# A change to a kernel

A Trainium2 kernel in Tile for eight cores. Each change is traced through the code before it is run; then its result is given, and at the end why.

## The inputs

From the reference program:

~~~python
D_MODEL = 1024
BATCH = 1
SEQ = 256
DEPTH = 1
DEC_BATCH = 1
DEC_SEQ = 512
PAST_LEN = 128
HEAD_DIM = 64
A_GROUPS = 4
A_WIDTH = A_GROUPS * HEAD_DIM
CHUNK = 128
B_HEADS = 4
B_WIDTH = B_HEADS * 2 * HEAD_DIM
C_HEADS = 4
C_WIDTH = C_HEADS * HEAD_DIM
MIX_WIDTH = A_WIDTH + B_WIDTH + C_WIDTH
IN_WIDTH = 2 * A_WIDTH + 3 * B_WIDTH + 3 * C_WIDTH
GRID_W = 64
NA_ROWS_MAX = 8
NA_COLS = 16
RPB_ROWS = 2 * NA_ROWS_MAX - 1
RPB_COLS = 2 * NA_COLS - 1
D_FF = ((8 * D_MODEL // 3 + 255) // 256) * 256
DEEPNORM_ALPHA = (2 * DEPTH) ** 0.25
DEEPNORM_BETA = (8 * DEPTH) ** -0.25
LN_EPS = 1e-5
Q_BLOCK = 128
kernel_name = 'hybrid_gmlp_diffattn_natten_encoder'
_first_inputs = setup_float32
_narrow_inputs = setup_float32
~~~

The reference program's inputs, by name, type and shape, before any split over the cores:

~~~text
x_prompt: bfloat16 [1, 256, 1024]
x_sample: bfloat16 [1, 512, 1024]
w_in: bfloat16 [1, 1024, 2816]
w_out: bfloat16 [1, 1024, 1024]
a_ln_g: bfloat16 [1, 256]
a_ln_b: bfloat16 [1, 256]
a_w_s: bfloat16 [1, 4, 128, 128]
a_b_s: bfloat16 [1, 4, 128]
b_lambda_q1: bfloat16 [1, 64]
b_lambda_k1: bfloat16 [1, 64]
b_lambda_q2: bfloat16 [1, 64]
b_lambda_k2: bfloat16 [1, 64]
b_subln_g: bfloat16 [1, 128]
c_rpb: bfloat16 [1, 4, 15, 31]
w_gate: bfloat16 [1, 1024, 2816]
w_up: bfloat16 [1, 1024, 2816]
w_down: bfloat16 [1, 2816, 1024]
ln_g: bfloat16 [1, 2, 1024]
ln_b: bfloat16 [1, 2, 1024]
~~~

## The kernel

This version passes the check below.

~~~python
import numpy as np
from concourse import mybir
import concourse.bass as bass
from concourse.libnrt import PhysicalAddress, get_dma_mask_from_physical, logical_to_physical_core_id
NARMS = 128
NCONST = 200
BF = mybir.dt.bfloat16
F32 = mybir.dt.float32
U32 = mybir.dt.uint32
I32 = mybir.dt.int32
NWARM = 5
ACT = mybir.ActivationFunctionType
ALU = mybir.AluOpType
HG = ("core_b", "hbm")
ALPHA = 2.0 ** 0.25
EPS = 1e-5
def input_shard_spec():
    return {
        "x_prompt": (None, "core_a", None),
        "x_sample": (None, "core_a", None),
        "w_gate": (None, None, HG),
        "w_up": (None, None, HG),
        "a_ln_g": (None, HG),
        "a_ln_b": (None, HG),
        "a_w_s": (None, HG, None, None),
        "a_b_s": (None, HG, None),
        "c_rpb": (None, HG, None, None),
    }
def const_table():
    p = np.arange(128)
    q = p % 64
    st = np.clip(q - 8, 0, 48)[:, None]
    k = np.arange(64)[None, :]
    tab = np.zeros((8, 128, NCONST), np.float32)
    tab[:, :, 0:64] = np.where((k >= st) & (k < st + 16), 0.0, -1e30)
    tab[:, :, 64:192] = 8.0 * np.eye(128)[::-1]
    for r in range(8):
        s, h = r // 4, r % 4
        f = -8.0 * 2.0 ** (-2.0 * (h + 1))
        tab[r, :, 192:197] = [-f, f, f * (2 * s - 1), 256 * f, 128 * f]
    return tab
def split_mask(src, dsts):
    free = 0xFFFF
    per = 16 // len(dsts)
    res = {}
    masks = [get_dma_mask_from_physical(src, d) for d in dsts]
    for i in sorted(range(len(dsts)), key=lambda i: bin(masks[i]).count("1")):
        mine = [e for e in range(16) if (masks[i] & free) >> e & 1][:per]
        m = sum(1 << e for e in mine)
        free &= ~m
        res[i] = m
    return [res[i] for i in range(len(dsts))]
def gather_masks(src, dst, n):
    m = get_dma_mask_from_physical(src, dst)
    es = [e for e in range(16) if m >> e & 1]
    return [sum(1 << e for e in es[i::n]) for i in range(n)]
def kernel(tc, ins, outs):
    nc = tc.nc
    pool_e = nc.gpsimd
    SYNC = mybir.DependencyInfo(mybir.DependencyClass.Sync, mybir.DependencyReason.DATA)
    NOSYNC = mybir.DependencyInfo(mybir.DependencyClass.NoSync, mybir.DependencyReason.DATA)
    class InOrder:
        def __init__(self, eng):
            self.eng, self.last = eng, None
        def __getattr__(self, name):
            fn = getattr(self.eng, name)
            def call(*a, **k):
                r = fn(*a, **k)
                ins = getattr(r, "ins", None)
                if ins is not None:
                    if self.last is not None:
                        tc.add_manual_dep(ins, self.last.name, NOSYNC)
                    self.last = ins
                return r
            return call
    sp, act, dve, pe = InOrder(nc.sync), InOrder(nc.scalar), InOrder(nc.vector), InOrder(nc.tensor)
    const_d = nc.inline_tensor(const_table())
    scr = nc.dram_tensor("rpb_scr", [3, 384], BF)
    with tc.sbuf_pool(name="sb", bufs=1) as pool, tc.psum_pool(name="pp", bufs=8) as pp:
        def T(shape, dt, name):
            return pool.tile(shape, dt, name=name, tag=name)
        def PS(dt=F32):
            return pp.tile([128, 512 if dt == F32 else 1024], dt, name="ps", tag="ps")
        x = T([128, 3, 1024], BF, "x")
        wi = T([128, 8, 704], BF, "wi")
        rrow = T([1, 3, 384], BF, "rrow")
        ws = T([128, 128], BF, "ws")
        brow = T([5, 128], BF, "brow")
        lrow = T([33, 128], BF, "lrow")
        gab = T([128, 2, 64], BF, "gab")
        cst = T([128, 192], F32, "cst")
        slo = T([128, 5], F32, "slo")
        trev = T([128, 3, 6, 64], BF, "trev")
        rp = ins["c_rpb"][0]
        xs_d = ins["x_sample"][0].rearrange("(a p) f -> p a f", p=128)
        warm = T([128, 512], BF, "warm")
        dve.memset(warm[:].bitcast(U32), 0)
        dve.memset(rrow[:].bitcast(U32), 0)
        dve.memset(brow[:], 0.0)
        i0 = T([128, 384], F32, "i0")
        pool_e.iota(i0[:], pattern=[[-1, 384]], base=128, channel_multiplier=1, allow_small_or_imprecise_dtypes=True)
        sp.dma_start(out=x[:, 0, :], in_=ins["x_prompt"][0])
        act.dma_start(out=x[:, 1, :], in_=xs_d[:, 0])
        act.dma_start(out=x[:, 2, :], in_=xs_d[:, 1])
        act.preload_act_table(ACT.Gelu_apprx_tanh)
        pid = nc.sync.partition_id()
        hh = pid % 4
        win = ins["w_in"][0].rearrange("(k p) f -> p k f", p=128)
        pida = nc.scalar.partition_id()
        ssa = pida // 4
        def wload(o, off, n):
            return sp.dma_start(out=wi[:, :, o:o + n], in_=win[:, :, bass.ds(hh * n + off, n)])
        CA, CKB, CQK, CV, CQB = 0, 128, 256, 384, 576
        wload(CKB, 1024, 128)
        wload(CQK, 2048, 64)
        act.dma_start(out=slo[:], in_=const_d[bass.ds(pida, 1), :, 192:197].rearrange("a p f -> (a p) f"))
        act.dma_start(out=rrow[:, 0, 64:64 + 217], in_=rp[0:1, 4:11, :].rearrange("a d c -> a (d c)"))
        act.dma_start(out=rrow[:, 1, 64:64 + 217].rearrange("a (d c) -> a d c", d=7), in_=rp[0:1, bass.ds((1 - ssa) * 8, 7), :])
        act.dma_start(out=rrow[:, 2, 64:64 + 93].rearrange("a (d c) -> a d c", d=3), in_=rp[0:1, bass.ds((2 - ssa) * 4, 3), :])
        wload(CQK + 64, 2304, 64)
        wload(CA, 0, 64)
        wload(CA + 64, 256, 64)
        wload(CQB, 512, 128)
        lam_names = ["b_lambda_q1", "b_lambda_k1", "b_lambda_q2", "b_lambda_k2"]
        for i, nm_ in enumerate(lam_names[:2]):
            sp.dma_start(out=brow[i:i + 1, 0:64], in_=ins[nm_][:])
        def late_loads():
            act.dma_start(out=scr[:].rearrange("w f -> (w f)").rearrange("(a f) -> a f", a=1), in_=rrow[:].rearrange("a w f -> a (w f)"))
        def later_loads(ev):
            d = wload(CV, 1536, 128)
            tc.add_manual_dep(d.ins, ev.ins.name, SYNC)
            wload(CV + 128, 2560, 64)
            for i, nm_ in enumerate(lam_names):
                if i > 1:
                    sp.dma_start(out=brow[i:i + 1, 0:64], in_=ins[nm_][:])
            sp.dma_start(out=brow[4:5, :], in_=ins["a_b_s"][0])
            sp.dma_start(out=cst[:], in_=const_d[bass.ds(pid, 1), :, 0:192].rearrange("a p f -> (a p) f"))
            for i, nm_ in enumerate(["a_ln_g", "a_ln_b"]):
                sp.dma_start(out=gab[:, i, :], in_=bass.AP(ins[nm_][:].tensor, offset=ins[nm_][:].offset, ap=[[0, 128], [1, 64]]))
            for w in range(3):
                for qb in range(2):
                    sp.dma_start(out=trev[64 * qb:64 * qb + 64, w], in_=bass.AP(scr[:].tensor, offset=w * 384 + 16 + 31 * qb, ap=[[1, 64], [31, 6], [1, 64]]))
            sp.dma_start(out=ws[:], in_=ins["a_w_s"][0, 0])
            sp.dma_start(out=lrow[32:33, :], in_=ins["b_subln_g"][:])
            sp.dma_start(out=lrow[0:16, :], in_=ins["ln_g"][0].rearrange("n (k p) -> (n k) p", p=128))
            sp.dma_start(out=lrow[16:32, :], in_=ins["ln_b"][0].rearrange("n (k p) -> (n k) p", p=128))
            load_bulk(13)
        wo = T([128, 2, 4, 1024], BF, "wo")
        wo_d = ins["w_out"][0]
        wgu = T([128, 8, 1408], BF, "wgu")
        wg_d = ins["w_gate"][0].rearrange("(k p) f -> p k f", p=128)
        wu_d = ins["w_up"][0].rearrange("(k p) f -> p k f", p=128)
        wd = T([128, 22, 1024], BF, "wd")
        wd_d = ins["w_down"][0].rearrange("(r f) d -> r f d", r=4)
        bulk = []
        for r in range(0, 4, 2):
            bulk.append((wo[0:64, 1, r:r + 2], wo_d[768 + 64 * r:896 + 64 * r].rearrange("(r p) d -> p r d", p=64)))
            bulk.append((wo[64:128, 1, r:r + 2], wo_d[64 * r:64 * r + 128].rearrange("(r p) d -> p r d", p=64)))
        for r in range(4):
            bulk.append((wo[:, 0, r], wo_d[256 + 128 * r:384 + 128 * r]))
        for k in range(8):
            bulk.append((wgu[:, k, 0:704], wg_d[:, k]))
        for k in range(8):
            bulk.append((wgu[:, k, 768:1408], wu_d[:, k, 0:640]))
            if k % 4 == 3:
                bulk.append((wgu[:, k - 3:k + 1, 704:768], wu_d[:, k - 3:k + 1, 640:704]))
        for m in range(5):
            for r in range(4):
                for c in range(2):
                    bulk.append((wd[:, 4 * m + r, 512 * c:512 * c + 512], wd_d[r, 128 * m:128 * m + 128, 512 * c:512 * c + 512]))
        for r in range(4):
            bulk.append((wd[64 * (r & 1):64 * (r & 1) + 64, 20 + r // 2, :], wd_d[r, 640:704, :]))
        def load_bulk(n, ev=None):
            for _ in range(n):
                o_, i_ = bulk.pop(0)
                d = sp.dma_start(out=o_, in_=i_)
                if ev is not None:
                    tc.add_manual_dep(d.ins, ev.ins.name, SYNC)
                    ev = None
        fin = T([128, 6, 1024], BF, "fin")
        pool_e.memset(fin[:].bitcast(U32), 0)
        kvp = T([128, 384], BF, "kBp")
        kcp = T([64, 384], BF, "kCp")
        vp = T([128, 3, 192], BF, "vp")
        stR = T([128, 4, 6], F32, "stR")
        mR = T([128, 2, 4, 96], BF, "mR")
        x1R = [T([128, 4, n, 96], BF, f"x1R{c}") for c, n in enumerate((2, 3, 3))]
        rsR = T([128, 4, 96], F32, "rsR")
        hR = [T([128, 4, 2, 96], BF, f"hR{i}") for i in range(2)]
        hR4 = T([128, 4, 96], BF, "hR4")
        hR5 = T([128, 2, 96], BF, "hR5")
        pidg = pool_e.partition_id()
        hg = pidg % 4
        pswarm = PS()
        for i in range(NWARM):
            pe.matmul(pswarm[:], lhsT=warm[:, 0:128], rhs=warm[:], start=True, stop=True)
        ident = T([128, 128], BF, "ident")
        dve.tensor_scalar(out=ident[:], in0=i0[:, 128:256], scalar1=0.0, scalar2=None, op0=ALU.is_equal)
        onesk = T([128, 128], BF, "onesk")
        dve.memset(onesk[:], 1.0 / 1024)
        ones1 = T([128, 128], BF, "ones1")
        dve.memset(ones1[:], 1.0 / 128)
        onesb = T([128, 128], BF, "onesb")
        dve.memset(onesb[:], 1.0)
        onesf = T([64, 128], F32, "onesf")
        dve.memset(onesf[:], 1.0)
        eps = T([128, 1], F32, "eps")
        dve.memset(eps[:], EPS)
        shared = [kvp[:], kcp[:], vp[:], stR[:], mR[:], x1R[0][:], x1R[1][:], x1R[2][:], rsR[:], hR[0][:], hR[1][:], hR4[:], hR5[:], fin[:]]
        with tc.collective(replica_groups=[list(range(8))], shared_outs=shared, sems=17) as cc:
            sk, skc, sv, sst, smc, smb, sx1a, sx1b, sx1c, srs, sh0, sh1, sh2, *sf = cc.sems
            def arms():
                for arm in tc.SwitchCoreId([mybir.EngineType.Pool], n=NARMS):
                    me = arm.logical % 8
                    base = arm.logical - me
                    yield me, [logical_to_physical_core_id(base + r, arm.node_id_4, trn_type="TRN2") for r in range(8)]
            def send(me, ph, lst, sem, masks=None):
                ms = masks or split_mask(ph[me], [ph[r] for r, _, _ in lst])
                tr = []
                for (r, dst, src), m in zip(lst, ms):
                    pa = PhysicalAddress.from_phys(ph[r])
                    tr.append(bass.RemoteDMATransfer(dma_engine_mask=m, srcs=[src], dsts=[bass.Dst(dst, rid=pa.rid, pnc=pa.pnc, write_sem=sem.sem)]))
                cc.remote_dma_fused(tr)
            xT = T([128, 8, 384], BF, "xT")
            for t in range(3):
                ps = PS(BF)
                for k in range(8):
                    pe.transpose(ps[:, k * 128:k * 128 + 128], x[:, t, k * 128:k * 128 + 128], ident[:])
                v = ps[:].rearrange("p (k n) -> p k n", k=8)
                dve.tensor_copy(out=xT[:, 0:4, t * 128:t * 128 + 128], in_=v[:, 0:4, :])
                act.copy(out=xT[:, 4:8, t * 128:t * 128 + 128], in_=v[:, 4:8, :])
            late_loads()
            ali = T([128, 1408], F32, "ali")
            dve.tensor_scalar(out=ali[:, 0:384], in0=i0[:], scalar1=slo[:, 0:1], scalar2=None, op0=ALU.mult)
            dve.tensor_scalar(out=ali[:, 384:768], in0=i0[:], scalar1=slo[:, 2:3], scalar2=slo[:, 3:4], op0=ALU.mult, op1=ALU.add)
            dve.scalar_tensor_tensor(out=ali[:, 0:384], in0=i0[:], scalar=slo[:, 1:2], in1=ali[:, 0:384], op0=ALU.mult, op1=ALU.min)
            dve.tensor_scalar(out=ali[:, 768:896], in0=i0[:, 128:256], scalar1=slo[:, 2:3], scalar2=slo[:, 4:5], op0=ALU.mult, op1=ALU.add)
            def proj(col, n=128):
                ps = PS()
                for k in range(8):
                    pe.matmul(ps[:n, 0:384], lhsT=wi[:, k, col:col + n], rhs=xT[:, k, :], start=k == 0, stop=k == 7)
                return ps
            kB = T([128, 384], BF, "kB")
            ps = proj(CKB)
            later_loads(dve.tensor_copy(out=kB[:], in_=ps[:, 0:384]))
            qC = T([64, 384], BF, "qC")
            kC = T([64, 384], BF, "kC")
            ps = proj(CQK)
            act.copy(out=kC[:], in_=ps[64:128, 0:384])
            dve.tensor_copy(out=qC[:], in_=ps[0:64, 0:384])
            xres = T([128, 8, 96], BF, "xres")
            pool_e.tensor_copy(out=xres[:], in_=xT[:, :, bass.ds(hg * 96, 96)])
            u = T([128, 3, 64], F32, "u")
            vg = T([128, 3, 64], F32, "vg")
            st = T([128, 6], F32, "st")
            junk = T([128, 64], F32, "junk")
            psA = PS()
            for t in range(3):
                for k in range(8):
                    pe.matmul(psA[:, t * 128:t * 128 + 128], lhsT=xT[:, k, t * 128:t * 128 + 128], rhs=wi[:, k, CA:CA + 128], start=k == 0, stop=k == 7)
            for t in range(3):
                act.activation(out=vg[:, t, :], in_=psA[:, t * 128 + 64:t * 128 + 128], func=ACT.Gelu_apprx_tanh, accum_out=st[:, t:t + 1])
                dve.tensor_tensor_reduce(out=junk[:], in0=vg[:, t, :], in1=vg[:, t, :], scale=1.0, scalar=0.0, op0=ALU.mult, op1=ALU.add, accum_out=st[:, 3 + t:4 + t])
            act.activation(out=u[:], in_=psA[:, 0:384].rearrange("p (t c) -> p t c", t=3)[:, :, 0:64], func=ACT.Gelu_apprx_tanh)
            for me, ph in arms():
                g = me & 4
                send(me, ph, [(me ^ 4, kvp[:], kB[:])], sk)
                send(me, ph, [(me ^ 4, kcp[:], kC[:])], skc)
                send(me, ph, [(g + r, stR[:, me & 3, :], st[:]) for r in range(4)], sst)
            cc.wait_inc(sk, 8, acquire=[kvp[:]])
            cc.wait_inc(skc, 8, acquire=[kcp[:]])
            cc.wait_inc(sst, 16, acquire=[stR[:]])
            act.preload_act_table(ACT.Exp)
            flip = T([128, 128], BF, "flip")
            pool_e.tensor_copy(out=flip[:], in_=cst[:, 64:192])
            maskb = T([128, 64], BF, "maskb")
            pool_e.tensor_copy(out=maskb[:], in_=cst[:, 0:64])
            zero = T([128, 1], F32, "zero")
            dve.memset(zero[:], 0.0)
            qB = T([128, 384], BF, "qB")
            ps = proj(CQB)
            dve.tensor_copy(out=qB[:], in_=ps[:, 0:384])
            vO = T([128, 3, 192], BF, "vO")
            psO = {}
            sb = [T([128, 512], F32, f"sb{i}") for i in range(3)]
            nsb = [0]
            pr = [T([128, 256 if i < 3 else 512], BF, f"pr{i}") for i in range(9)]
            aT = [T([128, 256 if i < 2 else 512], BF, f"aT{i}") for i in range(6)]
            dg = [T([128, 128], BF, f"dg{i}") for i in range(9)]
            nm = T([128, 9], F32, "nm")
            rs = T([128, 9], F32, "rs")
            rc = T([128, 9], F32, "rc")
            sq = T([128, 384], BF, "sq")
            mixB = T([128, 384], BF, "mixB")
            oB = T([128, 384], F32, "oB")
            mixCA = T([128, 384], BF, "mixCA")
            pss = {}
            def bias(t, a, off):
                if a == 0:
                    return t[:, 128:1408].rearrange("p (w c) -> p w c", c=640)[:, :, 0:128]
                return t[:, 0:768].rearrange("p (w c) -> p w c", w=2)[:, :, off:off + 256]
            def width(a):
                return 128 if a == 0 else 256
            def buf(a, j):
                return a * 3 + j
            def S(a, j):
                n = width(a)
                qs = slice(a * 128, a * 128 + 128)
                ks = slice(0, 128) if a == 0 else slice(128, 384)
                ps = pss[a, j] = PS()
                if j == 2:
                    lhs, own, peer = qC[:, qs], kC[:, ks], kcp[:, ks]
                else:
                    c = slice(64 * j, 64 * j + 64)
                    lhs, own, peer = qB[c, qs], kB[c, ks], kvp[c, ks]
                for w, keys in enumerate((own, peer)):
                    pe.matmul(ps[:, w * n:w * n + n], lhsT=lhs, rhs=keys, start=j < 2 or w == 0, stop=j < 2, skip_group_check=True)
                if j == 2:
                    for w in range(2):
                        e0 = 4 - 2 * a
                        tr = trev[:, w, e0:e0 + 4] if a else (trev[:, 0, 2:4], trev[:, 2, 0:2])[w]
                        pe.matmul(ps[:, w * n:w * n + n], lhsT=flip[:], rhs=tr.rearrange("p e c -> p (e c)"), start=False, stop=False, skip_group_check=True)
                    pe.matmul(ps[:, 0:2 * n].rearrange("p (e c) -> p e c", c=64), lhsT=ident[:], rhs=maskb[:].unsqueeze(1).to_broadcast([128, n // 32, 64]), start=False, stop=True, skip_group_check=True)
            def M(a, j):
                n, b, i = width(a), buf(a, j), a * 3 + j
                bi = zero[:].unsqueeze(1).to_broadcast([128, 2, n]) if j == 2 else bias(ali, a, (2 - a) * 128)
                ps = pss.pop((a, j))
                sb_ = sb[nsb[0] % 3]
                nsb[0] += 1
                dve.tensor_tensor_reduce(out=sb_[:, 0:2 * n].rearrange("p (w c) -> p w c", w=2), in0=ps[:, 0:2 * n].rearrange("p (w c) -> p w c", w=2), in1=bi, scale=-0.125, scalar=3e38, op0=ALU.add, op1=ALU.min, accum_out=nm[:, i:i + 1])
                act.activation(out=pr[b][:, 0:2 * n], in_=(ps if j == 2 else sb_)[:, 0:2 * n], func=ACT.Exp, bias=nm[:, i:i + 1], scale=0.125 if j == 2 else -1.0, accum_out=rs[:, i:i + 1])
            def D(a, *js):
                for j in js:
                    i = a * 3 + j
                    dve.reciprocal(out=rc[:, i:i + 1], in_=rs[:, i:i + 1])
                for j in js:
                    b, i = buf(a, j), a * 3 + j
                    if j == 1:
                        dve.tensor_scalar(out=dg[b][:], in0=ident[:], scalar1=rc[:, i:i + 1], scalar2=nlam[:], op0=ALU.mult, op1=ALU.mult)
                    else:
                        dve.tensor_scalar(out=dg[b][:], in0=ident[:], scalar1=rc[:, i:i + 1], scalar2=None, op0=ALU.mult)
            psT = {}
            def TB(a):
                n, b = width(a), buf(a, 0)
                t_ = psT["B", a] = PS()
                for kb in range(n // 64):
                    kc = slice(kb * 128, kb * 128 + 128)
                    pe.matmul(t_[:, kc], lhsT=pr[b][:, kc], rhs=dg[b][:], start=True, stop=False)
                    pe.matmul(t_[:, kc], lhsT=pr[b + 1][:, kc], rhs=dg[b + 1][:], start=False, stop=True)
            def TC(a):
                n, b = width(a), buf(a, 2)
                t_ = psT["C", a] = PS()
                for kb in range(n // 64):
                    kc = slice(kb * 128, kb * 128 + 128)
                    pe.matmul(t_[:, kc], lhsT=pr[b][:, kc], rhs=dg[b][:], start=True, stop=True)
            def E(g, a, copy):
                n = width(a)
                copy(out=aT[a * 2 + (g == "C")][:, 0:2 * n], in_=psT.pop((g, a))[:, 0:2 * n])
            def vtiles(a):
                return [vO[:, 0], vp[:, 0]] if a == 0 else [vO[:, 1], vO[:, 2], vp[:, 1], vp[:, 2]]
            def OB(a):
                qs = slice(a * 128, a * 128 + 128)
                b_ = "B" if a else "B0"
                if b_ not in psO:
                    psO[b_] = PS()
                vt = vtiles(a)
                for kb, v_ in enumerate(vt):
                    pe.matmul(psO[b_][:, qs], lhsT=v_[:, 0:128], rhs=aT[a * 2][:, kb * 128:kb * 128 + 128], start=kb == 0, stop=kb == len(vt) - 1)
            def SQ(c0, c1):
                qs = slice(128 * c0, 128 * c1)
                act.activation(out=sq[:, qs], in_=psO["B" if c0 else "B0"][:, qs], func=ACT.Square)
            def GB(c0, c1):
                qs = slice(128 * c0, 128 * c1)
                act.activation(out=oB[:, qs], in_=psO["B" if c0 else "B0"][:, qs], func=ACT.Copy, scale=g08[:])
            def RR(a):
                qs = slice(a * 128, a * 128 + 128)
                if "R" not in psO:
                    psO["R"] = PS()
                pe.matmul(psO["R"][:, a:a + 1], lhsT=sq[:, qs], rhs=ones1[:, 0:1], start=True, stop=True)
            def OC(a):
                qs = slice(a * 128, a * 128 + 128)
                if "C" not in psO:
                    psO["C"] = PS()
                vt = vtiles(a)
                for kb, v_ in enumerate(vt):
                    pe.matmul(psO["C"][0:64, qs], lhsT=v_[:, 128:192], rhs=aT[a * 2 + 1][:, kb * 128:kb * 128 + 128], start=kb == 0, stop=kb == len(vt) - 1)
            bcol = T([128, 5], F32, "bcol")
            wsT = T([128, 128], BF, "wsT")
            lp = T([64, 2], F32, "lp")
            el = T([128, 2], F32, "el")
            nlam = T([128, 1], F32, "nlam")
            psb = PS(BF)
            def V(t):
                ps = PS()
                for k in range(8):
                    pe.matmul(ps[:, 0:192], lhsT=xT[:, k, t * 128:t * 128 + 128], rhs=wi[:, k, CV:CV + 192], start=k == 0, stop=k == 7)
                act.copy(out=vO[:, t, :], in_=ps[:, 0:192])
            S(1, 0)
            S(1, 1)
            M(1, 0)
            S(2, 0)
            V(0)
            pe.transpose(psb[:, 0:5], brow[:], ident[0:5, 0:5])
            M(1, 1)
            dve.tensor_copy(out=bcol[:], in_=psb[:, 0:5])
            dve.tensor_tensor(out=lp[:], in0=bcol[0:64, 0:4:2], in1=bcol[0:64, 1:4:2], op=ALU.mult)
            S(2, 1)
            V(1)
            psl = PS()
            pe.matmul(psl[:, 0:2], lhsT=onesf[:], rhs=lp[:], start=True, stop=True)
            act.activation(out=el[:], in_=psl[:, 0:2], func=ACT.Exp)
            M(2, 0)
            V(2)
            tot = T([128, 6], F32, "tot")
            tA = T([128, 6], F32, "tA")
            pool_e.tensor_tensor(out=tot[:], in0=stR[:, 0], in1=stR[:, 1], op=ALU.add)
            pool_e.tensor_tensor(out=tA[:], in0=stR[:, 2], in1=stR[:, 3], op=ALU.add)
            pool_e.tensor_tensor(out=tot[:], in0=tot[:], in1=tA[:], op=ALU.add)
            pool_e.tensor_scalar(out=tot[:], in0=tot[:], scalar1=1.0 / 256, scalar2=None, op0=ALU.mult)
            msq = T([128, 3], F32, "msq")
            hv = T([128, 3], F32, "hv")
            pool_e.tensor_tensor(out=msq[:], in0=tot[:, 0:3], in1=tot[:, 0:3], op=ALU.mult)
            pool_e.tensor_tensor(out=msq[:], in0=tot[:, 3:6], in1=msq[:], op=ALU.subtract)
            pool_e.tensor_scalar(out=msq[:], in0=msq[:], scalar1=EPS, scalar2=None, op0=ALU.add)
            pool_e.tensor_scalar(out=hv[:], in0=msq[:], scalar1=-0.5, scalar2=None, op0=ALU.mult)
            rsA = T([128, 3], F32, "rsA")
            for me, ph in arms():
                send(me, ph, [(me ^ 4, vp[:], vO[:])], sv)
            cc.wait_inc(sv, 8, acquire=[vp[:]])
            dve.tensor_tensor(out=nlam[:], in0=el[:, 1:2], in1=el[:, 0:1], op=ALU.subtract)
            dve.tensor_scalar(out=nlam[:], in0=nlam[:], scalar1=-0.2, scalar2=None, op0=ALU.add)
            D(1, 0, 1)
            M(2, 1)
            S(0, 0)
            S(0, 1)
            TB(1)
            M(0, 0)
            E("B", 1, act.copy)
            M(0, 1)
            S(1, 2)
            D(2, 0, 1)
            dve.tensor_scalar(out=rsA[:].bitcast(I32), in0=msq[:].bitcast(I32), scalar1=-0.5, scalar2=1597463007.0, op0=ALU.mult, op1=ALU.add)
            for it in range(2):
                pool_e.tensor_tensor(out=tA[:, 0:3], in0=rsA[:], in1=rsA[:], op=ALU.mult)
                pool_e.tensor_tensor(out=tA[:, 0:3], in0=tA[:, 0:3], in1=hv[:], op=ALU.mult)
                pool_e.tensor_scalar(out=tA[:, 0:3], in0=tA[:, 0:3], scalar1=1.5, scalar2=None, op0=ALU.add)
                pool_e.tensor_tensor(out=rsA[:], in0=tA[:, 0:3], in1=rsA[:], op=ALU.mult)
            for t in range(3):
                pool_e.tensor_scalar(out=vg[:, t, :], in0=vg[:, t, :], scalar1=tot[:, t:t + 1], scalar2=rsA[:, t:t + 1], op0=ALU.subtract, op1=ALU.mult)
            vln = T([128, 3, 64], BF, "vln")
            pool_e.tensor_tensor(out=vg[:], in0=vg[:], in1=gab[:, 0:1, :].to_broadcast([128, 3, 64]), op=ALU.mult)
            pool_e.tensor_tensor(out=vln[:], in0=vg[:], in1=gab[:, 1:2, :].to_broadcast([128, 3, 64]), op=ALU.add)
            M(1, 2)
            TB(2)
            D(0, 0, 1)
            S(2, 2)
            E("B", 2, act.copy)
            TB(0)
            M(2, 2)
            pe.transpose(psb[:, 128:256], ws[:], ident[:])
            S(0, 2)
            cols = T([128, 33], F32, "cols")
            psc = PS(BF)
            pe.transpose(psc[:, 0:33], lrow[:], ident[0:33, 0:33])
            g08 = T([128, 1], F32, "g08")
            E("B", 0, dve.tensor_copy)
            OB(1)
            OB(2)
            dve.tensor_copy(out=cols[:], in_=psc[:, 0:33])
            dve.tensor_scalar(out=g08[:], in0=cols[:, 32:33], scalar1=0.8, scalar2=None, op0=ALU.mult)
            dve.tensor_copy(out=wsT[:], in_=psb[:, 128:256])
            SQ(1, 3)
            D(1, 2)
            M(0, 2)
            OB(0)
            TC(1)
            SQ(0, 1)
            act.preload_act_table(ACT.Sqrt)
            D(2, 2)
            E("C", 1, dve.tensor_copy)
            TC(2)
            D(0, 2)
            E("C", 2, dve.tensor_copy)
            OC(1)
            TC(0)
            psA = PS()
            pe.matmul(psA[:, 0:192], lhsT=wsT[:], rhs=vln[:].rearrange("p t c -> p (t c)"), start=True, stop=True)
            for a in range(3):
                RR(a)
            E("C", 0, dve.tensor_copy)
            OC(2)
            rsB = T([128, 3], F32, "rsB")
            rsq = T([128, 3], F32, "rsq")
            act.activation(out=rsB[:], in_=psO["R"][:, 0:3], func=ACT.Sqrt, bias=eps[:])
            GB(1, 3)
            GB(0, 1)
            aO = T([128, 3, 64], BF, "aO")
            dve.scalar_tensor_tensor(out=aO[:].rearrange("p t c -> p (t c)"), in0=psA[:, 0:192], scalar=bcol[:, 4:5], in1=u[:].rearrange("p t c -> p (t c)"), op0=ALU.add, op1=ALU.mult)
            OC(0)
            psa = PS(BF)
            for t in range(3):
                pe.transpose(psa[0:64, t * 128:t * 128 + 128], aO[:, t, :], ident[:])
            dve.reciprocal(out=rsq[:], in_=rsB[:])
            act.copy(out=mixCA[0:64, :], in_=psO["C"][0:64, 0:384])
            psB = PS()
            dr = T([128, 3, 128], BF, "dr")
            for t in range(3):
                dve.tensor_scalar(out=dr[:, t], in0=ident[:], scalar1=rsq[:, t:t + 1], scalar2=None, op0=ALU.mult)
            act.copy(out=mixCA[64:128, :], in_=psa[0:64, 0:384])
            for t in range(3):
                pe.matmul(psB[:, t * 128:t * 128 + 128], lhsT=onesb[:], rhs=dr[:, t], start=True, stop=True)
            ev = dve.tensor_tensor(out=mixB[:], in0=oB[:], in1=psB[:, 0:384], op=ALU.mult)
            mixes = ((1, mixCA, smc), (0, mixB, smb))
            for me, ph in arms():
                g = me & 4
                for i, buf_, sem_ in mixes:
                    send(me, ph, [(g + r, mR[:, i, me & 3, :], buf_[:, r * 96:r * 96 + 96]) for r in range(4)], sem_)
            for i, buf_, sem_ in mixes:
                cc.wait_inc(sem_, 16, acquire=[mR[:, i]])
            gtab = T([128, 8, 96], BF, "gtab")
            act.copy(out=gtab[:], in_=cols[:, 0:8].unsqueeze(2).to_broadcast([128, 8, 96]))
            btab = T([128, 8, 96], BF, "btab")
            act.copy(out=btab[:], in_=cols[:, 16:24].unsqueeze(2).to_broadcast([128, 8, 96]))
            pswarm = PS()
            for i in range(4):
                pe.matmul(pswarm[:], lhsT=warm[:, 0:128], rhs=warm[:], start=True, stop=True)
            load_bulk(13, ev)
            z = T([128, 8, 96], BF, "z")
            zq = T([128, 8, 96], BF, "zq")
            mean = T([128, 96], F32, "mean")
            m2 = T([128, 96], F32, "m2")
            rstd = T([128, 96], BF, "rstd")
            def resid_stats(pss, res, stats):
                for b in range(2):
                    for c in range(2):
                        k0 = 4 * b + 2 * c
                        zb = z[:, k0:k0 + 2].rearrange("p k n -> p (k n)")
                        dve.scalar_tensor_tensor(out=zb, in0=res[:, k0:k0 + 2].rearrange("p k n -> p (k n)"), scalar=ALPHA, in1=pss[k0 // 2][:, 0:192], op0=ALU.mult, op1=ALU.add)
                        stats(k0, z)
                        act.activation(out=zq[:, k0:k0 + 2].rearrange("p k n -> p (k n)"), in_=zb, func=ACT.Square)
                        stats(k0, zq)
            pss = [PS() for _ in range(4)]
            for idx in (1, 0):
                for p in range(4):
                    for r in range(4):
                        for m in range(2):
                            pe.matmul(pss[p][:, m * 96:m * 96 + 96], lhsT=wo[:, idx, r, (2 * p + m) * 128:(2 * p + m) * 128 + 128], rhs=mR[:, idx, r, :], start=idx == 1 and r == 0 and m == 0, stop=idx == 0 and r == 3, skip_group_check=True)
            x1 = T([128, 8, 96], BF, "x1")
            dgx = T([128, 8, 96], BF, "dgx")
            rs1 = T([128, 96], F32, "rs1")
            ps = PS()
            def stats1(k0, t_):
                c = 0 if t_ is z else 96
                for k in (k0, k0 + 1):
                    pe.matmul(ps[:, c:c + 96], lhsT=onesk[:], rhs=t_[:, k], start=k == 0 and c == 0, stop=k == 7, skip_group_check=True)
            resid_stats(pss, xres, stats1)
            std = T([128, 96], BF, "std")
            bst = T([128, 3, 96], BF, "bst")
            pswarm = PS()
            for i in range(14):
                pe.matmul(pswarm[:], lhsT=warm[:, 0:128], rhs=warm[:], start=True, stop=True)
            dve.tensor_copy(out=mean[:], in_=ps[:, 0:96])
            meanb = T([128, 96], BF, "meanb")
            act.copy(out=meanb[:], in_=mean[:])
            dve.tensor_tensor(out=m2[:], in0=mean[:], in1=mean[:], op=ALU.mult)
            dve.tensor_tensor(out=m2[:], in0=ps[:, 96:192], in1=m2[:], op=ALU.subtract)
            act.activation(out=std[:], in_=m2[:], func=ACT.Sqrt, bias=eps[:])
            act.activation(out=m2[:], in_=m2[:], func=ACT.Sqrt, bias=eps[:])
            act.preload_act_table(ACT.Silu)
            pieces = ((0, 2, sx1a), (2, 5, sx1b), (5, 8, sx1c))
            for k0, k1, _ in pieces:
                n, zc, dc = k1 - k0, z[:, k0:k1], dgx[:, k0:k1]
                dve.tensor_tensor(out=dc, in0=zc, in1=meanb[:].unsqueeze(1).to_broadcast([128, n, 96]), op=ALU.subtract)
                dve.tensor_tensor(out=dc, in0=dc, in1=gtab[:, k0:k1], op=ALU.mult)
                dve.tensor_tensor(out=bst[:, 0:n], in0=std[:].unsqueeze(1).to_broadcast([128, n, 96]), in1=btab[:, k0:k1], op=ALU.mult)
                ev = dve.tensor_tensor(out=dc, in0=dc, in1=bst[:, 0:n], op=ALU.add)
            dve.reciprocal(out=rs1[:], in_=m2[:])
            for me, ph in arms():
                g = me & 4
                for c, (k0, k1, sem_) in enumerate(pieces):
                    send(me, ph, [(g + r, x1R[c][:, me & 3], dgx[:, k0:k1]) for r in range(4)], sem_)
                send(me, ph, [(g + r, rsR[:, me & 3], rs1[:]) for r in range(4)], srs)
            for c, (k0, k1, sem_) in enumerate(pieces):
                cc.wait_inc(sem_, 16, acquire=[x1R[c][:]])
            cc.wait_inc(srs, 16, acquire=[rsR[:]])
            load_bulk(len(bulk), ev)
            for o_, nm_, n_ in ((x[0:96, 1, :], "ln_b", 96), (x[0:1, 2, :], "ln_g", 1)):
                src = ins[nm_][0, 1:2]
                sp.dma_start(out=o_, in_=bass.AP(src.tensor, offset=src.offset, ap=[[0, n_], [1, 1024]]))
            pool_e.tensor_tensor(out=x1[:], in0=dgx[:], in1=rs1[:].unsqueeze(1).to_broadcast([128, 8, 96]), op=ALU.mult)
            for k in range(8):
                pool_e.tensor_scalar(out=x[:, 0, k * 128:k * 128 + 128], in0=ident[:], scalar1=cols[:, 8 + k:9 + k], scalar2=None, op0=ALU.mult)
            hB = [T([128, 4, 2, 96], BF, f"hB{i}") for i in range(2)]
            h4 = T([128, 4, 96], BF, "h4")
            h5 = T([64, 4, 96], BF, "h5")
            sg = [T([128, 384], BF, f"sg{i}") for i in range(2)]
            def up(col, ps=None, ks=range(8)):
                ps = ps or PS()
                for k in ks:
                    pe.matmul(ps[:, 0:384].rearrange("p (s n) -> p s n", s=4), lhsT=wgu[:, k, col:col + 128], rhs=x1R[(k > 1) + (k > 4)][:, :, k - (0, 2, 5)[(k > 1) + (k > 4)], :], start=k == 0, stop=k == 7)
                return ps
            first = {c: PS() for c in (0, 768, 128, 896)}
            for ks in (range(2), range(2, 5)):
                for c in first:
                    up(c, first[c], ks)
            tu = [T([128, 384], BF, f"tu{i}") for i in range(2)]
            rsF = rsR[:].rearrange("p s n -> p (s n)")
            for m in range(6):
                s_, g_, u_ = sg[m % 2], sb[m % 2][:, 0:384], tu[m % 2]
                if m < 5:
                    pg, pu = [up(c, first.get(c), range(5 if c in first else 0, 8)) for c in (128 * m, 768 + 128 * m)]
                    dve.tensor_tensor(out=g_, in0=pg[:, 0:384], in1=rsF, op=ALU.mult)
                    act.activation(out=s_[:], in_=g_, func=ACT.Silu)
                    dst = hB[m // 2][:, :, m % 2, :] if m < 4 else h4[:]
                    dve.tensor_tensor(out=u_[:], in0=pu[:, 0:384], in1=rsF, op=ALU.mult)
                    dve.tensor_tensor(out=dst, in0=u_[:].rearrange("p (s n) -> p s n", s=4), in1=s_[:].rearrange("p (s n) -> p s n", s=4), op=ALU.mult)
                else:
                    pg = up(640)
                    dve.tensor_tensor(out=g_[0:64, :], in0=pg[0:64, 0:384], in1=rsF[0:64], op=ALU.mult)
                    act.activation(out=s_[0:64, :], in_=g_[0:64, :], func=ACT.Silu)
                    dve.tensor_tensor(out=u_[0:64, :], in0=pg[64:128, 0:384], in1=rsF[0:64], op=ALU.mult)
                    dve.tensor_tensor(out=h5[:], in0=u_[0:64, :].rearrange("p (s n) -> p s n", s=4), in1=s_[0:64, :].rearrange("p (s n) -> p s n", s=4), op=ALU.mult)
                if m in (1, 3):
                    b = m // 2
                    for me, ph in arms():
                        g = me & 4
                        send(me, ph, [(g + r, hR[b][:, me & 3], hB[b][:, r]) for r in range(4)], (sh0, sh1)[b])
                    cc.wait_inc((sh0, sh1)[b], 16, acquire=[hR[b][:]])
            for me, ph in arms():
                g = me & 4
                q = me & 3
                ms = split_mask(ph[me], [ph[g + r] for r in range(4)])
                send(me, ph, [(g + r, hR4[:, q, :], h4[:, r]) for r in range(4)], sh2, ms)
                send(me, ph, [(g + r, hR5[64 * (q & 1):64 * (q & 1) + 64, q // 2, :], h5[:, r]) for r in range(4)], sh2, ms)
            cc.wait_inc(sh2, 32, acquire=[hR4[:], hR5[:]])
            act.preload_act_table(ACT.Sqrt)
            pss = [PS() for _ in range(4)]
            order = [(hR[m // 2][:, r, m % 2, :], 4 * m + r) for m in range(4) for r in range(4)]
            order += [(hR4[:, r, :], 16 + r) for r in range(4)] + [(hR5[:, q, :], 20 + q) for q in range(2)]
            for part in (order[:16], order[16:]):
                for p in range(4):
                    for rhs, kt in part:
                        for m in range(2):
                            pe.matmul(pss[p][:, m * 96:m * 96 + 96], lhsT=wd[:, kt, (2 * p + m) * 128:(2 * p + m) * 128 + 128], rhs=rhs, start=kt == 0 and m == 0, stop=kt == 21, skip_group_check=True)
            psM, psY = PS(), [PS(), PS()]
            def stats2(k0, t_):
                c = 0 if t_ is z else 1
                for k in (k0, k0 + 1):
                    pe.matmul(psM[0:96, c:c + 1], lhsT=t_[:, k], rhs=onesk[:, 0:1], start=k == 0 and c == 0, stop=k == 7, skip_group_check=True)
                    if c == 0:
                        pe.matmul(psR[:, 0:96], lhsT=onesk[:], rhs=z[:, k], start=k == 0, stop=k == 7)
                for k in (k0, k0 + 1) if c == 0 else ():
                    pe.matmul(psY[k // 4][0:96, k % 4 * 128:k % 4 * 128 + 128], lhsT=z[:, k], rhs=x[:, 0, k * 128:k * 128 + 128], start=k % 4 == 0, stop=False, skip_group_check=True)
            psR = PS()
            resid_stats(pss, x1, stats2)
            nmr = T([1, 96], BF, "nmr")
            mc = T([96, 1], F32, "mc")
            sd = T([96, 1], F32, "sd")
            act.activation(out=nmr[:], in_=psR[0:1, 0:96], func=ACT.Copy, scale=-1.0)
            dve.tensor_scalar(out=mc[:], in0=psM[0:96, 0:1], scalar1=psM[0:96, 0:1], scalar2=None, op0=ALU.mult)
            dve.tensor_tensor(out=sd[:], in0=psM[0:96, 1:2], in1=mc[:], op=ALU.subtract)
            act.activation(out=sd[:], in_=sd[:], func=ACT.Sqrt, bias=eps[0:96])
            for c in range(2):
                pe.matmul(psY[c][0:96, :], lhsT=nmr[:], rhs=x[0:1, 2, 512 * c:512 * c + 512], start=False, stop=True, skip_group_check=True)
            dve.reciprocal(out=sd[:], in_=sd[:])
            y = T([96, 1024], BF, "y")
            for c in range(4):
                cs = slice(256 * c, 256 * c + 256)
                dve.scalar_tensor_tensor(out=y[:, cs], in0=psY[c // 2][0:96, 256 * (c % 2):256 * (c % 2) + 256], scalar=sd[:], in1=x[0:96, 1, cs], op0=ALU.mult, op1=ALU.add)
            for me, ph in arms():
                h, s_ = me & 3, me >> 2
                runs = {0: [(0, 96, 0, 0)], 1: [(0, 32, 0, 96), (32, 64, 1, 0)], 2: [(0, 64, 1, 64), (64, 32, 2, 0)], 3: [(0, 96, 2, 32)]}[h]
                for c in range(4):
                    cs = slice(256 * c, 256 * c + 256)
                    lst = []
                    for y0, n, t, p0 in runs:
                        t_ = s_ if t == 0 else 1 + 2 * s_ + t
                        lst.append((0, fin[p0:p0 + n, t_, cs], y[y0:y0 + n, cs]))
                    send(me, ph, lst, sf[c], gather_masks(ph[me], ph[0], len(lst)))
                if me == 0:
                    for c in range(4):
                        cc.wait_inc(sf[c], 4 * 16 + 4 * 8, acquire=[fin[:, :, 256 * c:256 * c + 256]])
        for c in range(4):
            cs = slice(256 * c, 256 * c + 256)
            sp.dma_start(out=outs[0][0, :, cs].rearrange("(t p) f -> p t f", p=128), in_=fin[:, 0:2, cs])
            act.dma_start(out=outs[1][0, :, cs].rearrange("(t p) f -> p t f", p=128), in_=fin[:, 2:6, cs])
~~~

## The check

Each version is built for the chip and then run in the instruction-level simulator with its race detector on. The run must end, and the outputs must be finite and agree with the reference within bounds. A version can fail by a data race, a semaphore race, a deadlock, NaN or inf, wrong values, a read of memory that it has not written, or a refusal by the build. The simulator fills memory that was never written with NaN and refuses most reads of bytes that still belong to an earlier tile. Tile gives a tile its slot at its first write; tiles of one tag take their slots in the order in which the code first writes them, while other ready work may be reordered; a deadlock over slots is found when the kernel is built.

## Change 1, to the kernel above

~~~diff
--- before.py
+++ after.py
@@ -112,15 +112,15 @@
             return sp.dma_start(out=wi[:, :, o:o + n], in_=win[:, :, bass.ds(hh * n + off, n)])
         CA, CKB, CQK, CV, CQB = 0, 128, 256, 384, 576
         wload(CKB, 1024, 128)
-        wload(CQK, 2048, 64)
+        wload(CQB, 512, 128)
         act.dma_start(out=slo[:], in_=const_d[bass.ds(pida, 1), :, 192:197].rearrange("a p f -> (a p) f"))
         act.dma_start(out=rrow[:, 0, 64:64 + 217], in_=rp[0:1, 4:11, :].rearrange("a d c -> a (d c)"))
         act.dma_start(out=rrow[:, 1, 64:64 + 217].rearrange("a (d c) -> a d c", d=7), in_=rp[0:1, bass.ds((1 - ssa) * 8, 7), :])
         act.dma_start(out=rrow[:, 2, 64:64 + 93].rearrange("a (d c) -> a d c", d=3), in_=rp[0:1, bass.ds((2 - ssa) * 4, 3), :])
-        wload(CQK + 64, 2304, 64)
         wload(CA, 0, 64)
         wload(CA + 64, 256, 64)
-        wload(CQB, 512, 128)
+        wload(CQK, 2048, 64)
+        wload(CQK + 64, 2304, 64)
         lam_names = ["b_lambda_q1", "b_lambda_k1", "b_lambda_q2", "b_lambda_k2"]
         for i, nm_ in enumerate(lam_names[:2]):
             sp.dma_start(out=brow[i:i + 1, 0:64], in_=ins[nm_][:])
@@ -243,13 +243,14 @@
             kB = T([128, 384], BF, "kB")
             ps = proj(CKB)
             later_loads(dve.tensor_copy(out=kB[:], in_=ps[:, 0:384]))
-            qC = T([64, 384], BF, "qC")
-            kC = T([64, 384], BF, "kC")
-            ps = proj(CQK)
-            act.copy(out=kC[:], in_=ps[64:128, 0:384])
-            dve.tensor_copy(out=qC[:], in_=ps[0:64, 0:384])
+            for me, ph in arms():
+                send(me, ph, [(me ^ 4, kvp[:], kB[:])], sk)
+            cc.wait_inc(sk, 8, acquire=[kvp[:]])
             xres = T([128, 8, 96], BF, "xres")
             pool_e.tensor_copy(out=xres[:], in_=xT[:, :, bass.ds(hg * 96, 96)])
+            qB = T([128, 384], BF, "qB")
+            ps = proj(CQB)
+            dve.tensor_copy(out=qB[:], in_=ps[:, 0:384])
             u = T([128, 3, 64], F32, "u")
             vg = T([128, 3, 64], F32, "vg")
             st = T([128, 6], F32, "st")
@@ -262,25 +263,12 @@
                 act.activation(out=vg[:, t, :], in_=psA[:, t * 128 + 64:t * 128 + 128], func=ACT.Gelu_apprx_tanh, accum_out=st[:, t:t + 1])
                 dve.tensor_tensor_reduce(out=junk[:], in0=vg[:, t, :], in1=vg[:, t, :], scale=1.0, scalar=0.0, op0=ALU.mult, op1=ALU.add, accum_out=st[:, 3 + t:4 + t])
             act.activation(out=u[:], in_=psA[:, 0:384].rearrange("p (t c) -> p t c", t=3)[:, :, 0:64], func=ACT.Gelu_apprx_tanh)
-            for me, ph in arms():
-                g = me & 4
-                send(me, ph, [(me ^ 4, kvp[:], kB[:])], sk)
-                send(me, ph, [(me ^ 4, kcp[:], kC[:])], skc)
-                send(me, ph, [(g + r, stR[:, me & 3, :], st[:]) for r in range(4)], sst)
-            cc.wait_inc(sk, 8, acquire=[kvp[:]])
-            cc.wait_inc(skc, 8, acquire=[kcp[:]])
-            cc.wait_inc(sst, 16, acquire=[stR[:]])
             act.preload_act_table(ACT.Exp)
-            flip = T([128, 128], BF, "flip")
-            pool_e.tensor_copy(out=flip[:], in_=cst[:, 64:192])
-            maskb = T([128, 64], BF, "maskb")
-            pool_e.tensor_copy(out=maskb[:], in_=cst[:, 0:64])
             zero = T([128, 1], F32, "zero")
             dve.memset(zero[:], 0.0)
-            qB = T([128, 384], BF, "qB")
-            ps = proj(CQB)
-            dve.tensor_copy(out=qB[:], in_=ps[:, 0:384])
             vO = T([128, 3, 192], BF, "vO")
+            qC = T([64, 384], BF, "qC")
+            kC = T([64, 384], BF, "kC")
             psO = {}
             sb = [T([128, 512], F32, f"sb{i}") for i in range(3)]
             nsb = [0]
@@ -398,19 +386,20 @@
             S(1, 0)
             S(1, 1)
             M(1, 0)
-            S(2, 0)
-            V(0)
-            pe.transpose(psb[:, 0:5], brow[:], ident[0:5, 0:5])
+            ps = proj(CQK)
             M(1, 1)
-            dve.tensor_copy(out=bcol[:], in_=psb[:, 0:5])
-            dve.tensor_tensor(out=lp[:], in0=bcol[0:64, 0:4:2], in1=bcol[0:64, 1:4:2], op=ALU.mult)
-            S(2, 1)
-            V(1)
-            psl = PS()
-            pe.matmul(psl[:, 0:2], lhsT=onesf[:], rhs=lp[:], start=True, stop=True)
-            act.activation(out=el[:], in_=psl[:, 0:2], func=ACT.Exp)
-            M(2, 0)
-            V(2)
+            act.copy(out=kC[:], in_=ps[64:128, 0:384])
+            dve.tensor_copy(out=qC[:], in_=ps[0:64, 0:384])
+            for me, ph in arms():
+                g = me & 4
+                send(me, ph, [(g + r, stR[:, me & 3, :], st[:]) for r in range(4)], sst)
+                send(me, ph, [(me ^ 4, kcp[:], kC[:])], skc)
+            cc.wait_inc(skc, 8, acquire=[kcp[:]])
+            cc.wait_inc(sst, 16, acquire=[stR[:]])
+            flip = T([128, 128], BF, "flip")
+            pool_e.tensor_copy(out=flip[:], in_=cst[:, 64:192])
+            maskb = T([128, 64], BF, "maskb")
+            pool_e.tensor_copy(out=maskb[:], in_=cst[:, 0:64])
             tot = T([128, 6], F32, "tot")
             tA = T([128, 6], F32, "tA")
             pool_e.tensor_tensor(out=tot[:], in0=stR[:, 0], in1=stR[:, 1], op=ALU.add)
@@ -424,6 +413,18 @@
             pool_e.tensor_scalar(out=msq[:], in0=msq[:], scalar1=EPS, scalar2=None, op0=ALU.add)
             pool_e.tensor_scalar(out=hv[:], in0=msq[:], scalar1=-0.5, scalar2=None, op0=ALU.mult)
             rsA = T([128, 3], F32, "rsA")
+            S(2, 0)
+            V(0)
+            pe.transpose(psb[:, 0:5], brow[:], ident[0:5, 0:5])
+            dve.tensor_copy(out=bcol[:], in_=psb[:, 0:5])
+            dve.tensor_tensor(out=lp[:], in0=bcol[0:64, 0:4:2], in1=bcol[0:64, 1:4:2], op=ALU.mult)
+            S(2, 1)
+            V(1)
+            psl = PS()
+            pe.matmul(psl[:, 0:2], lhsT=onesf[:], rhs=lp[:], start=True, stop=True)
+            act.activation(out=el[:], in_=psl[:, 0:2], func=ACT.Exp)
+            M(2, 0)
+            V(2)
             for me, ph in arms():
                 send(me, ph, [(me ^ 4, vp[:], vO[:])], sv)
             cc.wait_inc(sv, 8, acquire=[vp[:]])
@@ -431,14 +432,6 @@
             dve.tensor_scalar(out=nlam[:], in0=nlam[:], scalar1=-0.2, scalar2=None, op0=ALU.add)
             D(1, 0, 1)
             M(2, 1)
-            S(0, 0)
-            S(0, 1)
-            TB(1)
-            M(0, 0)
-            E("B", 1, act.copy)
-            M(0, 1)
-            S(1, 2)
-            D(2, 0, 1)
             dve.tensor_scalar(out=rsA[:].bitcast(I32), in0=msq[:].bitcast(I32), scalar1=-0.5, scalar2=1597463007.0, op0=ALU.mult, op1=ALU.add)
             for it in range(2):
                 pool_e.tensor_tensor(out=tA[:, 0:3], in0=rsA[:], in1=rsA[:], op=ALU.mult)
@@ -450,6 +443,14 @@
             vln = T([128, 3, 64], BF, "vln")
             pool_e.tensor_tensor(out=vg[:], in0=vg[:], in1=gab[:, 0:1, :].to_broadcast([128, 3, 64]), op=ALU.mult)
             pool_e.tensor_tensor(out=vln[:], in0=vg[:], in1=gab[:, 1:2, :].to_broadcast([128, 3, 64]), op=ALU.add)
+            S(0, 0)
+            S(0, 1)
+            TB(1)
+            M(0, 0)
+            E("B", 1, act.copy)
+            M(0, 1)
+            S(1, 2)
+            D(2, 0, 1)
             M(1, 2)
             TB(2)
             D(0, 0, 1)
@@ -530,40 +531,44 @@
             mean = T([128, 96], F32, "mean")
             m2 = T([128, 96], F32, "m2")
             rstd = T([128, 96], BF, "rstd")
-            def resid_stats(pss, res, stats):
-                for b in range(2):
-                    for c in range(2):
-                        k0 = 4 * b + 2 * c
-                        zb = z[:, k0:k0 + 2].rearrange("p k n -> p (k n)")
-                        dve.scalar_tensor_tensor(out=zb, in0=res[:, k0:k0 + 2].rearrange("p k n -> p (k n)"), scalar=ALPHA, in1=pss[k0 // 2][:, 0:192], op0=ALU.mult, op1=ALU.add)
-                        stats(k0, z)
-                        act.activation(out=zq[:, k0:k0 + 2].rearrange("p k n -> p (k n)"), in_=zb, func=ACT.Square)
-                        stats(k0, zq)
+            def resid(p, pss, res):
+                k0 = 2 * p
+                zb = z[:, k0:k0 + 2].rearrange("p k n -> p (k n)")
+                dve.scalar_tensor_tensor(out=zb, in0=res[:, k0:k0 + 2].rearrange("p k n -> p (k n)"), scalar=ALPHA, in1=pss[p][:, 0:192], op0=ALU.mult, op1=ALU.add)
+                act.activation(out=zq[:, k0:k0 + 2].rearrange("p k n -> p (k n)"), in_=zb, func=ACT.Square)
             pss = [PS() for _ in range(4)]
+            ps, psm = PS(), PS()
+            def stats1(k0, t_):
+                d_ = psm if t_ is z else ps
+                for k in (k0, k0 + 1):
+                    pe.matmul(d_[:, 0:96], lhsT=onesk[:], rhs=t_[:, k], start=k == 0, stop=k == 7)
             for idx in (1, 0):
                 for p in range(4):
                     for r in range(4):
                         for m in range(2):
                             pe.matmul(pss[p][:, m * 96:m * 96 + 96], lhsT=wo[:, idx, r, (2 * p + m) * 128:(2 * p + m) * 128 + 128], rhs=mR[:, idx, r, :], start=idx == 1 and r == 0 and m == 0, stop=idx == 0 and r == 3, skip_group_check=True)
+                    if idx == 0:
+                        resid(p, pss, xres)
+                        if p > 0:
+                            stats1(2 * p - 2, z)
+                        if p > 1:
+                            stats1(2 * p - 4, zq)
+            stats1(6, z)
+            stats1(4, zq)
+            stats1(6, zq)
             x1 = T([128, 8, 96], BF, "x1")
             dgx = T([128, 8, 96], BF, "dgx")
             rs1 = T([128, 96], F32, "rs1")
-            ps = PS()
-            def stats1(k0, t_):
-                c = 0 if t_ is z else 96
-                for k in (k0, k0 + 1):
-                    pe.matmul(ps[:, c:c + 96], lhsT=onesk[:], rhs=t_[:, k], start=k == 0 and c == 0, stop=k == 7, skip_group_check=True)
-            resid_stats(pss, xres, stats1)
             std = T([128, 96], BF, "std")
             bst = T([128, 3, 96], BF, "bst")
             pswarm = PS()
             for i in range(14):
                 pe.matmul(pswarm[:], lhsT=warm[:, 0:128], rhs=warm[:], start=True, stop=True)
-            dve.tensor_copy(out=mean[:], in_=ps[:, 0:96])
+            dve.tensor_copy(out=mean[:], in_=psm[:, 0:96])
             meanb = T([128, 96], BF, "meanb")
             act.copy(out=meanb[:], in_=mean[:])
             dve.tensor_tensor(out=m2[:], in0=mean[:], in1=mean[:], op=ALU.mult)
-            dve.tensor_tensor(out=m2[:], in0=ps[:, 96:192], in1=m2[:], op=ALU.subtract)
+            dve.tensor_tensor(out=m2[:], in0=ps[:, 0:96], in1=m2[:], op=ALU.subtract)
             act.activation(out=std[:], in_=m2[:], func=ACT.Sqrt, bias=eps[:])
             act.activation(out=m2[:], in_=m2[:], func=ACT.Sqrt, bias=eps[:])
             act.preload_act_table(ACT.Silu)
@@ -637,11 +642,7 @@
             pss = [PS() for _ in range(4)]
             order = [(hR[m // 2][:, r, m % 2, :], 4 * m + r) for m in range(4) for r in range(4)]
             order += [(hR4[:, r, :], 16 + r) for r in range(4)] + [(hR5[:, q, :], 20 + q) for q in range(2)]
-            for part in (order[:16], order[16:]):
-                for p in range(4):
-                    for rhs, kt in part:
-                        for m in range(2):
-                            pe.matmul(pss[p][:, m * 96:m * 96 + 96], lhsT=wd[:, kt, (2 * p + m) * 128:(2 * p + m) * 128 + 128], rhs=rhs, start=kt == 0 and m == 0, stop=kt == 21, skip_group_check=True)
+            psR = PS()
             psM, psY = PS(), [PS(), PS()]
             def stats2(k0, t_):
                 c = 0 if t_ is z else 1
@@ -651,8 +652,20 @@
                         pe.matmul(psR[:, 0:96], lhsT=onesk[:], rhs=z[:, k], start=k == 0, stop=k == 7)
                 for k in (k0, k0 + 1) if c == 0 else ():
                     pe.matmul(psY[k // 4][0:96, k % 4 * 128:k % 4 * 128 + 128], lhsT=z[:, k], rhs=x[:, 0, k * 128:k * 128 + 128], start=k % 4 == 0, stop=False, skip_group_check=True)
-            psR = PS()
-            resid_stats(pss, x1, stats2)
+            for part in (order[:16], order[16:]):
+                for p in range(4):
+                    for rhs, kt in part:
+                        for m in range(2):
+                            pe.matmul(pss[p][:, m * 96:m * 96 + 96], lhsT=wd[:, kt, (2 * p + m) * 128:(2 * p + m) * 128 + 128], rhs=rhs, start=kt == 0 and m == 0, stop=kt == 21, skip_group_check=True)
+                    if kt == 21:
+                        resid(p, pss, x1)
+                        if p > 0:
+                            stats2(2 * p - 2, z)
+                        if p > 1:
+                            stats2(2 * p - 4, zq)
+            stats2(6, z)
+            stats2(4, zq)
+            stats2(6, zq)
             nmr = T([1, 96], BF, "nmr")
             mc = T([96, 1], F32, "mc")
             sd = T([96, 1], F32, "sd")
~~~

### Trace

1. Hunks in order.
 - Loads: `wload(CQB, ...)` moves to second; the two CQK loads go last. Same `wi` columns.
 - Projections: `proj(CQK)` leaves this place; the `sk` send and wait move here with their own `arms()`; `proj(CQB)` moves up.
 - Post-gelu: the combined send and its three waits go; `flip`, `maskb` move; `qC`, `kC` are declared later.
 - Attention start: `proj(CQK)`, its copies, and the `sst`/`skc` sends and waits sit around `M(1, 1)`; `S(2,0)` through `V(2)` follow the `tot` block.
 - `rsA` and the Pool normalisation precede `S(0, 0)`.
 - First layer norm: `resid` per p; sums split over banks `psm` and `ps`.
 - Second layer norm: `psR` is created earlier; `resid` and `stats2` interleave with the wd matmuls.

2. Load slices. CQB=576 with 128 columns covers 576:704, and CQK covers 256:384 in two halves. The bytes and widths are unchanged. `proj(CQB)` and `proj(CQK)` each read only their own columns plus `xT`, which has been written by the transposes. Tile derives the load-to-matmul waits from those accesses, so the order on the sync queue decides only time.

3. Removed waits. The removed block held `sk` 8, `skc` 8 and `sst` 16. Each appears again once: `cc.wait_inc(sk, 8, acquire=[kvp[:]])`, then `skc`, then `sst`. The sends into them are the same lists with the same default masks: one destination for `sk` and `skc`, four for `sst`. Is there a second increment source on any of them? `sk` is named in one send, `skc` in one, `sst` in one. No wait can be met by a different phase's increments.

4. Readers of the received buffers. `kvp` is first read in `S(1, 0)`, after the `sk` wait. `kcp` is first read in `S(1, 2)`, after the `skc` wait. `stR` is first read by `tot`, after the `sst` wait. The received tiles are still in `shared`, so an earlier arrival of `kB` lands in bytes that nothing else writes. No stale read is visible.

5. Cross-core cycle? `S(1,0)` needs the peer's `kB`; the peer sends it before any of its own work that needs `kvp`. `kC` is copied after `M(1,1)`, which needs `S(1,1)`, hence `kvp`. The peer's `kcp` wait therefore needs only this core's `kvp`, which came from the peer's earlier send. `st` comes from `psA`, without peer data. The graph runs `sk`, then `S`/`M`, then `sst`/`skc`, then `sv`. It has no back edge, even if Pool runs everything in code order.

6. Engine-local order. `InOrder` keeps PE, ACT and DVE in code order.
 - On PE, `proj(CQK)` follows `S(1,1)`.
 - On ACT, `act.copy(out=kC...)` follows the exp of `M(1,1)`.
 - On DVE, the `qC` copy follows the reduce of `M(1,1)`.
 - The DVE `rsA` line waits for Pool's `msq`, which waits for peers' `st`; those sends need only `kC` and `st`. No DVE instruction after `rsA` feeds them.
 No cycle here.

7. Names and first writes. `flip` and `maskb` are closure names in `S`, used only with j==2; both are assigned before `S(1, 2)`. `qC` and `kC` are written before that call too. `nlam` needs `el`, whose activation stands before `M(2, 0)`; `D(1, 0, 1)` comes after both `nlam` lines. `vln` is written before its matmul and `gab` is loaded in `later_loads`. The order of `M` calls is 10, 11, 20, 21, 00, 01, 12, so `sb` rotation by `nsb` is unchanged.

8. PSUM slots in attention, eight of tag `ps`. S10 and S11 give two live; M(1,0) frees one. CQK makes two, and M(1,1) with both copies empties them. Then S20, V0, psb: V0 is freed by its copy, two remain. S21 makes three; V1, psl and V2 are transient; M(2,0) frees S20 and M(2,1) frees S21. psb, S00, S01 and TB(1) peak at four. From `M(1, 2)` onward the order is the old one. Each release depends only on earlier code, so eight slots suffice.

9. First layer norm flags. p=0: `resid`. p=1: `stats1(0, z)`. p=2: z(2), zq(0). p=3: z(4), zq(2). Tail: z(6), zq(4), zq(6). `psm` thus gets k=0..7 in order with start at 0 and stop at 7; `ps` likewise. Does either start clear another's bits? The Trainium skill's PSUM page says a starting matmul clears the 2 KiB bank of its output only; `psm`, `ps` and `pss` are separate tiles, one bank each. Live tiles are 4+2=6, with warm tiles transient. The evacuations read `psm[:, 0:96]` and `ps[:, 0:96]`, matching the new columns. `stats1` looks `ps` up when called, before any rebinding.

10. `resid(p)` reads `pss[p]` after that p's matmuls with idx 0, r=3, m=1, its last contribution, while PE writes `pss[p+1]`, another bank. Column m=1 is overwritten on first touch because m=0's start cleared the bits, and idx 1 finishes before idx 0 begins. `zb` is `[128,192]`, as before, with the same operand memories.

11. Second layer norm. `if kt == 21` uses the loop variable left over. `order[:16]` ends with kt=15, so nothing fires; `order[16:]` ends with `(hR5[:, 1, :], 21)`, so it fires for each p. By then `pss[p]` has all 22 terms.

12. `stats2` in the new order: z(0); z(2), zq(0); z(4), zq(2); z(6), zq(4), zq(6). For `psM`, the only start is k=0, c=0. Column 1 is first written by zq(0), after that start, with its bit clear, so it overwrites; then it adds. Could column 0's stop at k=7 spoil zq(4) and zq(6)? The same PSUM page says the last flag has no observable effect, and `skip_group_check=True` covers the group check. `psR` gets k=0..7; `psY[0]` starts at k=0 and `psY[1]` at k=4, each in its own bank.

13. Slots here: `pss` 4, `psM` 1, `psR` 1, `psY` 2 = exactly 8. Is a ninth needed while all live? The gate/up tiles end with DVE reads that precede the `sh2` wait, and no `PS()` follows. First writes come in code order: pss0..3, psM, psR, psY0, psY1. The fit is exact, with nothing waiting on a later release.

14. Interleaved PE stalls: after `pss[1]`, `stats2(0, z)` waits for DVE's `resid(0)`, which needs only `pss[0]` and `x1`. `z` and `zq` are rewritten after first-norm readers; Tile tracks those reads. No cycle or race.

15. Weighing: no fault has been followed to a failure. The riskiest change is the eight-slot second norm with interleaved accumulation; the count in step 13 and the single start in `psM` close it. The early `sk` exchange is closed by its own wait before `S(1, 0)`. One added switch of arms costs code size, whose limit is not printed. The forecast is a pass.

Verdict before the run: it passes the check (chance of passing: 88 in 100).

### Result

The version passed the check.

## Why change 1 passed

A near version read memory that it had not written, or went out of bounds:

~~~text
concourse.bass_interp.WorkerFailure: Worker process crashed during simulation: 1 (exit code 1), 2 (exit code 1), 3 (exit code 1), 4 (exit code 1), 5 (exit code 1), 6 (exit code 1), 7 (exit code 1), 8 (exit code 1)
Worker 1 raised RuntimeError: Attempt to read data for sbuf tensor kBp_142 (id: 22) accessed memory that's uninitialized
(The other workers' errors are in this exception's `raised`, and on stderr.)
~~~

From that version to this one:

~~~diff
--- before.py
+++ after.py
@@ -244,4 +244,7 @@
             ps = proj(CKB)
             later_loads(dve.tensor_copy(out=kB[:], in_=ps[:, 0:384]))
+            for me, ph in arms():
+                send(me, ph, [(me ^ 4, kvp[:], kB[:])], sk)
+            cc.wait_inc(sk, 8, acquire=[kvp[:]])
             xres = T([128, 8, 96], BF, "xres")
             pool_e.tensor_copy(out=xres[:], in_=xT[:, :, bass.ds(hg * 96, 96)])
@@ -390,8 +393,6 @@
             for me, ph in arms():
                 g = me & 4
-                send(me, ph, [(me ^ 4, kvp[:], kB[:])], sk)
                 send(me, ph, [(g + r, stR[:, me & 3, :], st[:]) for r in range(4)], sst)
                 send(me, ph, [(me ^ 4, kcp[:], kC[:])], skc)
-            cc.wait_inc(sk, 8, acquire=[kvp[:]])
             cc.wait_inc(skc, 8, acquire=[kcp[:]])
             cc.wait_inc(sst, 16, acquire=[stR[:]])
~~~

The easiest place to break is the split exchange. `S(1, 0)` and `S(1, 1)` read `kvp` as `peer`, taken from `kvp[c, ks]`, and the peer's `kB` send is the only writer of `kvp`.

The deciding rule is a settled fact: by default `cc.wait_inc` executes nothing and holds no engine. Of the accesses of the buffers in `acquire=`, it makes only the later ones wait for the count. A read written above the line is therefore unordered with the arrival.

Here `cc.wait_inc(sk, 8, acquire=[kvp[:]])` follows the early `arms()` send and stands well before `S(1, 0)`, so all `kvp` readers come after it.

In the near version that wait, and the `sk` send, stood beside the `sst` and `skc` sends, after `S(1, 0)`, `S(1, 1)` and `M(1, 1)`. The message names "sbuf tensor kBp_142", the tile named `"kBp"`, as "uninitialized". The only readers of `kvp` above that wait are the peer-key matmuls of `S(1, 0)` and `S(1, 1)`, with `S(1, 0)` first in PE order; the message does not name the instruction.

`kcp` and `stR` keep the same order: `kcp` is first read in `S(1, 2)`, `stR` in the `tot` sums, both below their waits. Neither version was run on a chip.

The trace in hindsight. The forecast was right. Step 4 decided it: "`kvp` is first read in `S(1, 0)`, after the `sk` wait", the very order the near version lacked. Recounted: the tail gives `kt == 21` only in `order[16:]`; the second norm holds 4 + 1 + 1 + 2 = 8 PSUM tiles; the `M` order is as stated up to `M(1, 2)`, with `M(2, 2)` and `M(0, 2)` following unchanged, and the `stats1` and `stats2` sequences are as stated. The result settles in the build and simulator the exact eight-slot fit of step 13, the absence of a cycle asked about in steps 5 and 6, and the added switch of arms in step 15, whose code-size limit is not printed. The accumulation in `psM` of step 12 agreed with the reference.

To carry over. When a change moves a receive or its reader, check that every read of the received tile stands after the `cc.wait_inc` that lists the tile in `acquire=`, since the declaration orders only later accesses.
